# A change to a kernel

A Trainium2 kernel in raw Bass. Each change is traced through the code before it is run; then its result is given, and at the end why.

## The inputs

From the reference program:

~~~python
D_MODEL = 2048
BATCH = 1
SEQ = 256
DEPTH = 1
DEC_BATCH = 8
DEC_SEQ = 4
PAST_LEN = 256
PAGE_SIZE = 128
N_HEADS = 16
HEAD_DIM = 64
D_ATTN = N_HEADS * HEAD_DIM
D_CONV = 1024
CONV_W = 3
D_FF = ((8 * D_MODEL // 3 + 255) // 256) * 256
Q_BLOCK = 128
RMS_EPS = 1e-6
ATTN_SCALE = HEAD_DIM ** -0.5
FORGET_BIAS_INIT = 4.0
IN_SIZES = (D_ATTN, D_ATTN, D_ATTN, N_HEADS, D_CONV, D_CONV, D_CONV, D_MODEL, D_MODEL)
N_IN = sum(IN_SIZES)
kernel_name = "fox_shortconv_gated_hybrid_step"
_drawn_inputs = setup_inputs
def setup_inputs(seed: int = 0) -> dict:
    key = jax.random.key(seed)
    ks = jax.random.split(key, 24)
    n_pages = PAST_LEN // PAGE_SIZE
    n_pool = (DEC_BATCH * n_pages * 5) // 4
    nrm = lambda k, shape, s=1.0: jax.random.normal(k, shape, jnp.float32) * s
    page_table = jax.random.permutation(ks[0], n_pool)[:DEC_BATCH * n_pages]
    page_table = page_table.reshape(DEC_BATCH, n_pages).astype(jnp.int32)
    return {
        "x_prompt": nrm(ks[1], (BATCH, SEQ, D_MODEL)),
        "x_sample": nrm(ks[2], (DEC_BATCH, DEC_SEQ, D_MODEL)),
        "cache_k": nrm(ks[3], (DEPTH, n_pool, PAGE_SIZE, N_HEADS, HEAD_DIM)),
        "cache_v": nrm(ks[4], (DEPTH, n_pool, PAGE_SIZE, N_HEADS, HEAD_DIM)),
        "cache_logf": jax.nn.log_sigmoid(FORGET_BIAS_INIT + nrm(ks[5], (DEPTH, n_pool, PAGE_SIZE, N_HEADS), 0.5)),
        "state_conv": nrm(ks[6], (DEPTH, DEC_BATCH, CONV_W - 1, D_CONV)),
        "page_table": page_table,
        "c_prompt": nrm(ks[7], (BATCH, D_MODEL)),
        "c_sample": nrm(ks[8], (DEC_BATCH, D_MODEL)),
        "w_ada": nrm(ks[9], (DEPTH, D_MODEL, 6 * D_MODEL), 0.5 * D_MODEL ** -0.5),
        "b_ada": nrm(ks[10], (DEPTH, 6 * D_MODEL), 0.02),
        "g_pre1": 1.0 + nrm(ks[11], (DEPTH, D_MODEL), 0.02),
        "w_in": nrm(ks[12], (DEPTH, D_MODEL, N_IN), D_MODEL ** -0.5),
        "b_f": FORGET_BIAS_INIT + nrm(ks[13], (DEPTH, N_HEADS), 0.5),
        "w_conv": nrm(ks[14], (DEPTH, CONV_W, D_CONV), CONV_W ** -0.5),
        "w_oa": nrm(ks[15], (DEPTH, D_ATTN, D_MODEL), D_ATTN ** -0.5),
        "w_ob": nrm(ks[16], (DEPTH, D_CONV, D_MODEL), D_CONV ** -0.5),
        "w_o": nrm(ks[17], (DEPTH, D_MODEL, D_MODEL), D_MODEL ** -0.5),
        "g_post1": 1.0 + nrm(ks[18], (DEPTH, D_MODEL), 0.02),
        "g_pre2": 1.0 + nrm(ks[19], (DEPTH, D_MODEL), 0.02),
        "w_ffn_in": nrm(ks[20], (DEPTH, D_MODEL, 2 * D_FF), D_MODEL ** -0.5),
        "w_ffn_out": nrm(ks[21], (DEPTH, D_FF, D_MODEL), D_FF ** -0.5),
        "g_post2": 1.0 + nrm(ks[22], (DEPTH, D_MODEL), 0.02),
    }
def setup_inputs(seed=0):
    import zlib
    import numpy as np
    out = dict(_drawn_inputs(seed))
    spreads = {}
    factors = {'cache_logf': 8.0, 'g_post1': 8.0, 'g_pre2': 23.221, 'g_post2': 33.091}
    for name, (base, spread) in spreads.items():
        noise = np.random.default_rng([zlib.crc32(name.encode()), seed]).standard_normal(out[name].shape)
        drawn = base * np.exp(spread * noise) if base else spread * noise
        out[name] = __import__('jax').numpy.asarray(drawn.astype(out[name].dtype))
    for name, factor in factors.items():
        out[name] = (out[name] * factor).astype(out[name].dtype)
    return out
~~~

## The kernel

This version passes the check below. Parts that the changes do not touch are left out, as marked.

~~~python
from contextlib import ExitStack, contextmanager
import numpy as np
import concourse.bass as bass
import concourse.mybir as mybir
from concourse.alu_op_type import AluOpType as ALU
F32 = mybir.dt.float32
F32R = mybir.dt.float32r
I32 = mybir.dt.int32
ACT = mybir.ActivationFunctionType
AX = mybir.AxisListType
P = 128
EPS = 1e-6
# ... lines 13 to 18 left out
class Own:
    def __init__(self, eng, sem):
        self.eng, self.sem, self.n, self.turn = eng, sem, 0, 0
    def mark(self, ins):
        ins.then_inc(self.sem, 1)
        self.n += 1
    def step(self):
        self.eng.sem_inc(self.sem, 1)
        self.n += 1
    def wait(self, n=None):
        self.eng.wait_ge(self.sem, (self.n if n is None else n) + self.turn)
# ... lines 30 to 38 left out
def layer(nc, x_prompt, x_sample, cache_k, cache_v, cache_logf, state_conv, page_table, c_prompt,
# ... lines 40 to 42 left out
    _, TP, D = x_prompt.shape
    SB, ST, _ = x_sample.shape
    TS = SB * ST
    NT = TP + TS
    _, POOL, PAGE, H, DH = cache_k.shape
    NPG = page_table.shape[1]
    DA = H * DH
# ... lines 50 to 52 left out
    KT = D // P
# ... lines 54 to 56 left out
    NC = 1 + SB
    NMOD = 6
    SCALE = DH ** -0.5
    PAST = NPG * PAGE
    assert PAGE == P and NPG == 2 and DH == 64 and TP == 2 * P and CW == 3 and KT == 16
# ... lines 62 to 64 left out
    CU = CF + H
# ... lines 66 to 71 left out
    X_DVE = 10
# ... lines 73 to 116 left out
    PIECE = 2
# ... lines 118 to 128 left out
    ROW_BANK = (4, 5, 4, 5, 6, 7, 6, 7, 2, 3, 7, 2)
    KEYS = PAST + TS
    CT = KA // 2
    ctx = ExitStack()
    with ctx:
# ... lines 134 to 136 left out
        at = [base]
        def place(name, shape, dt=F32, where=None):
            size = 4 * int(np.prod(shape[1:]))
            if where is None:
                where = at[0]
                at[0] += -(-size // 32) * 32
            assert where % 32 == 0, name
            return nc.alloc_sbuf_tensor_at(name, shape, dt, offset=where)
        ident = place("ident", [P, P])
# ... lines 146 to 154 left out
        sel = place("sel", [H, KA, 2 * ST])
# ... lines 156 to 158 left out
        cq = place("cq", [H, TS])
        lf = place("lf", [H, NT])
        lfr = place("lfr", [P, 3, H])
        bf = place("bf", [H, 1])
# ... lines 163 to 166 left out
        lfc = place("lfc", [P, SB, NPG, H], where=at[0] - -(-4 * NT // 32) * 32)
# ... lines 168 to 175 left out
        R = at[0]
# ... lines 177 to 195 left out
        st_rows = place("st_rows", [SB * 2, DC], where=off_act + D * 4 + 1024)
        xn = [place(f"xn{j}", [P, SK, NT], where=o_qkv + j * SK * NT * 4) for j in range(2)]
        o = o_qkv
        z_p = place("z_p", [P, KC, CW - 1 + TP], where=o); o += KC * (CW - 1 + TP) * 4
        z_s = place("z_s", [P, KC, SB, CW - 1 + ST], where=o); o += KC * SB * (CW - 1 + ST) * 4
        u_t = place("u_t", [P, MT, NT], where=o); o += MT * NT * 4
        conv = place("conv", [P, MT, NT], where=o); o += MT * NT * 4
        acc_C = place("acc_C", [P, MT, NT], where=o - MT * NT * 4)
        acc_B = place("acc_B", [P, MT, NT], where=tail)
        acc_u1 = place("acc_u1", [P, MT, NT], where=o_qkv + 3 * B_ACT8)
        acc_C1 = place("acc_C1", [P, MT, NT], where=o_qkv + 3 * B_ACT8 + MT * NT * 4)
        acc_half = (u_t, acc_C, acc_B, acc_u1, acc_C1)
        o = o_qkv + 20480
        lfz = place("lfz", [H, NT], where=o); o += NT * 4
        lfe = place("lfe", [H, NT], where=o); o += NT * 4
        st_T = place("st_T", [P, KC, SB, 2], where=o); o += KC * SB * 2 * 4
        wf = place("wf", [P, KT, H], where=o); o += KT * H * 4
        assert o <= o_qkv + 3 * B_ACT8
        z_end = place("z_end", [P, KC, 2 + 2 * SB], where=tail)
        z_rows = place("z_rows", [2 + 2 * SB, DC], where=tail + 576)
        assert tail + 576 + DC * 4 <= top
        o_hi = place("o_hi", [P, KA, NT], F32R, where=R)
        o_lo = place("o_lo", [P, KA, NT], F32R, where=R + B_ACT8)
        k_rows = place("k_rows", [P, 3, DA], where=R)
        upto = place("upto", [P, TP], where=R + 3 * DA * 4)
        after = place("after", [P, P], where=R + 3 * DA * 4 + TP * 4)
        suf = place("suf", [P, SB, NPG, H], where=R + 3 * DA * 4 + (TP + P) * 4)
# ... lines 223 to 229 stand in the diff
        v_rows = [place("v_rows0", [P, 2, 512], where=w + KA * KEYS * 4)]
        assert KA * KEYS * 4 + 2 * 512 * 4 <= 2 * SK * SN * 4
        w = off_split + 2 * SK * SN * 4
        v_rows.append(place("v_rows1", [P, 2, 512], where=w)); w += 2 * 512 * 4
        v_new = place("v_new", [TS, DA], where=w); w += DA * 4
        pT_s = place("pT_s", [P, 3 * P], where=w); w += 3 * P * 4
        pT_p = [place(f"pT_p{j}", [P, 3 * P], where=w + j * 3 * P * 4) for j in range(2)]; w += 6 * P * 4
        s_s = place("s_s", [P, KEYS], where=w); w += KEYS * 4
        assert w <= off_split + 2 * SPLIT * SK * SN * 4, w - off_split
        w = tail
        s_p = [place(f"s_p{j}", [P, 3 * P], where=w + j * 3 * P * 4) for j in range(2)]; w += 6 * P * 4
        o_s = place("o_s", [P, 2 * P], where=w); w += 2 * P * 4
        assert w <= top
        y_hi = place("y_hi", [P, KC, NT], F32R, where=o_qkv)
        y_lo = place("y_lo", [P, KC, NT], F32R, where=o_qkv + B_ACT8)
        m_T = place("m_T", [P, KT, NT], where=o_qkv + 2 * B_ACT8)
        gate_a = place("gate_a", [P, MT, NT], where=R + 2 * B_ACT8)
        gate_b = place("gate_b", [P, MT, NT], where=R + 2 * B_ACT8 + MT * NT * 4)
        r_T = place("r_T", [P, KT, NT], where=R)
        sq4b = place("sq4b", [P, SK, NT], where=off_act + (KT - SK) * NT * 4)
        x1A = place("x1A", [P, KT, NT], where=off_act + KT * NT * 4)
        ada_o = [place(f"ada_o{s}", [P, SK, SN], where=R + KT * NT * 4 + s * SK * SN * 4) for s in range(RAW)]
        assert R + KT * NT * 4 + RAW * SK * SN * 4 <= o_qkv + 2 * B_ACT8
        ada_t = [place(f"ada_t{s}", [P, SK, SN], where=o_qkv + 2 * B_ACT8 + s * SK * SN * 4) for s in range(2)]
        ada_t += ada_o[2:4]
        assert o_qkv + 2 * B_ACT8 + 2 * SK * SN * 4 <= tail
        hid = place("hid", [P, KF, NT], where=R)
# ... lines 257 to 260 left out
        bank = [ctx.enter_context(nc.psum_tensor(f"bank{b}", [P, 512], F32)) for b in range(8)]
# ... lines 262 to 268 left out
        raw_turn, mm_turn, ada_turn, bank_turn = (sem(n) for n in (
            "raw_turn", "mm_turn", "ada_turn", "bank_turn"))
# ... lines 271 to 280 left out
        x_upd, x_early, early_lo, x_act = sem("x_upd"), sem("x_early"), sem("early_lo"), sem("x_act")
        gate_done, m_done = sem("gate_done"), sem("m_done")
        f_ps, f_z, f_ln, f_lf, lfr_ps, lfr_done, cum_ps, cum_done = (sem(n) for n in (
            "f_ps", "f_z", "f_ln", "f_lf", "lfr_ps", "lfr_done", "cum_ps", "cum_done"))
# ... lines 285 to 304 left out
        def x_copied(kt):
            return (bank_turn, kt + 1) if kt < X_DVE else (x_act, kt - X_DVE + 1)
# ... lines 307 to 323 left out
        def sample_out(e):
            rows = slice(DH * e, DH * e + DH)
# ... lines 326 to 331 left out
        def _(sp):
# ... lines 333 to 395 left out
            def load_mix(i, t):
# ... lines 397 to 408 left out
                if t in (4, 10):
                    sp.wait_ge(raw_turn, N_MIX + PER_MIX * i + t + 1)
                    sp.sem_inc(own_sp, 1)
# ... lines 412 to 490 left out
        def _(pe):
            def product(n, first, last, G, kt0, hi, lo, buf, between=None, inside=None, tiles=SK):
                pe.wait_ge(raw_turn, RAW + n + 1)
                for mt in range(MT):
# ... lines 495 to 498 left out
                    if first:
                        pe.wait_ge(bank_turn, BT + MT * G + mt + 1)
                    cols = slice(mt * P, mt * P + P)
                    for a in range(tiles):
                        acc, kt = bank[mt][:, 0:NT], kt0 + a
                        pe.matmul(acc, w_hi[buf][:, a, cols], lo[:, kt, :], start=first and a == 0, stop=False)
                        pe.matmul(acc, w_hi[buf][:, a, cols], hi[:, kt, :], start=False, stop=False)
                        mm = pe.matmul(acc, w_lo[buf][:, a, cols], hi[:, kt, :], start=False,
                                       stop=last and a == tiles - 1)
                    mm.then_inc(mm_turn, 1)
            def ada_slot(q, use, ring=ada, full=ada_full, cols=slice(0, SN)):
                pe.wait_ge(full[q], 16 * use)
                for a in range(SK):
                    mm = pe.matmul(bank[4][32 * a:32 * a + 32, 0:cols.stop - cols.start], cT[:, SK * q + a, :],
                                   ring[q % len(ring)][:, a, cols],
                                   start=q == 0, stop=q == SK - 1, tile_position=(0, 32 * a))
                mm.then_inc(ada_turn, 1)
            def ada_transpose(g, tiles=MT):
                pe.wait_ge(ada_copied, g + 2)
                pe.wait_ge(ada_mods, g + 1)
                for m in range(tiles):
                    mm = pe.transpose(bank[5][:, m * P:m * P + P], ada_sb[:, m * P:m * P + P], ident[:, :])
                mm.then_inc(ada_T, 1)
            pe.sem_inc(mm_turn, MT * SPLIT)
            pe.sem_inc(ada_turn, RAW)
            pe.sem_inc(ada_T, 1)
# ... lines 525 to 530 left out
            for kt in range(KT):
                mm = pe.transpose(bank[6][:, NC * kt:NC * (kt + 1)], c_rows[:, kt * P:kt * P + P], ident[0:NC, 0:NC])
            mm.then_inc(cT_ps, 1)
            def turn_rows_in():
                pe.wait_ge(s_rows, 16 * 7)
                nv, nb = 4 * KT + CW * KC, NMOD * KT
                pe.transpose(bank[5][:, 0:nv], vec_rows[:, :], ident[0:nv, 0:nv])
                pe.transpose(bank[5][:, P:P + nb], b_rows[:, :], ident[0:nb, 0:nb])
                for kt in range(KC):
                    mm = pe.transpose(bank[5][:, 2 * P + 2 * SB * kt:2 * P + 2 * SB * (kt + 1)],
                                      st_rows[:, kt * P:kt * P + P], ident[0:2 * SB, 0:2 * SB])
                mm.then_inc(rows_ps, 1)
            def turn_x(kt):
# ... lines 544 to 546 left out
                for b in range(3):
                    rows = min(P, NT - b * P)
                    mm = pe.transpose(bank[kt % 4][:, b * P:b * P + rows], x_rows[0:rows, b, kt * P:kt * P + P],
                                      ident[0:rows, 0:rows])
                mm.then_inc(x_ps, 1)
# ... lines 552 to 579 left out
            for b in range(3):
                rows = min(P, NT - b * P)
                mm = pe.matmul(bank[7][:, b * P:b * P + rows], ones[0:rows, 0:P], diag[0:rows, b, 0:rows],
                               start=True, stop=True)
            mm.then_inc(diag_ps, 1)
# ... lines 585 to 638 left out
                ada_beside(A_B1, t, ada)
            pe.wait_ge(s_wf, 16)
            for k0 in range(0, KT, SK):
                for part in (a_lo, a_hi):
                    for a in range(SK):
                        mm = pe.matmul(bank[6][32 * a:32 * a + H, 0:NT], wf[:, k0 + a, :],
                                       part[:, k0 + a, :].bitcast(F32), start=k0 == 0 and part is a_lo,
                                       stop=k0 == KT - SK and part is a_hi, tile_position=(0, 32 * a))
            mm.then_inc(f_ps, 1)
            def turn_z():
                pe.wait_ge(z_ready, 1)
                pe.wait_ge(f_z, 1)
                for kt in range(KC):
                    mm = pe.transpose(bank[6 + kt // 4][0:2 + 2 * SB, (kt % 4) * P:(kt % 4) * P + P],
                                      z_end[:, kt, :], ident[:, :])
                mm.then_inc(z_ps, 1)
            def turn_lf():
                pe.wait_ge(f_lf, 1)
                pe.wait_ge(z_out, 1)
                for b in range(3):
                    rows = min(P, NT - b * P)
                    mm = pe.transpose(bank[6][0:rows, H * b:H * b + H], lf[:, b * P:b * P + rows], ident[0:H, 0:H])
                mm.then_inc(lfr_ps, 1)
            def sums_of_lf():
                pe.wait_ge(sums_ready, 1)
                pe.wait_ge(lfr_done, 1)
                pe.wait_ge(s_lfc, 16 * SB * NPG)
                pages = lfc[:, :, :, :]
# ... lines 667 to 678 stand in the diff
                pe.wait_ge(rowT_a, 1)
                pe.wait_ge(rowT_d, 1)
                for s in range(SB):
                    for pg in range(NPG):
                        c0 = (s % 2) * PAST + pg * P
                        mm = pe.transpose(bank[4 + s // 2][0:H, c0:c0 + P], suf[:, s, pg, :], ident[:, :])
                mm.then_inc(sufT_ps, 1)
            def turn_rows(n):
                name, half, b = ROWS[n]
                rows = min(P, NT - b * P)
                for j in range(4):
                    mm = pe.transpose(bank[ROW_BANK[n]][0:rows, j * P:j * P + P],
                                      (kT if name == "k" else vT)[:, 4 * half + j, b * P:b * P + rows], ident[:, :])
                mm.then_inc(rowT_ps, 1)
            def turn_k(s, ns):
                j = s % 2
                if ns[0] == 0:
                    pe.wait_ge(raw_full[2 * j], 16 * (R_PAGES + NPG * (s // 2 + 1)))
                    if s > 0:
                        pe.wait_ge(sK_a, 2 * s)
                        pe.wait_ge(sK_d, 2 * s)
                    if s > 1:
                        pe.wait_ge(sP_out, s - 1)
                        pe.wait_ge(sO_sb, s - 1)
                for n in ns:
                    if n == 2:
                        pe.wait_ge(sK_a, 2 * s + 1)
                    if n == 3:
                        pe.wait_ge(sK_d, 2 * s + 1)
                    for f in range(4):
                        mm = pe.transpose(bank[4 + n % 2][:, f * P:f * P + P], raw[2 * j][:, n, f * P:f * P + P],
                                          ident[:, :])
                    mm.then_inc(sK_ps, 1)
            def first_rows(mt):
# ... lines 713 to 718 left out
                if mt == 3:
                    pe.wait_ge(bank_turn, BT + MT * (G_QKV + 4))
                    turn_rows(6)
                    turn_rows(7)
            for u in range(QKV):
                t = u % PER_HALF
                product(N_QKV + u, t % 4 == 0, t % 4 == 3, G_QKV + u // 4, SK * (t % 4), a_hi, a_lo, u % SPLIT,
                        None, first_rows if u == QKV - 1 else None)
                if u in ADA_AT:
                    ada_group(A_QKV + ADA_AT.index(u))
                if u - 1 in ADA_AT:
                    ada_transpose(A_QKV + ADA_AT.index(u - 1))
                if u == 0:
                    turn_z()
                if u == 3:
                    turn_lf()
                if u == 19:
                    sums_of_lf()
                    pe.wait_ge(ada_copied, ADA_MAIN + 1)
                    pe.wait_ge(ada_mods, ADA_MAIN + 1)
                    pe.wait_ge(bank_turn, BT + MT * (G_QKV + 3))
                    turn_rows(0)
                    turn_rows(1)
                if u == 20:
                    turn_suf()
                if u == 21:
                    pe.wait_ge(sufT_done, 1)
                    pe.wait_ge(bank_turn, BT + MT * (G_QKV + 6))
                    for n in range(2, 6):
                        turn_rows(n)
            def scores(s):
                if s >= SB:
                    return
# ... lines 752 to 761 stand in the diff
                              tile_position=(DH * j, 0), skip_group_check=True)
                for j in range(2):
                    rows = slice(DH * j, DH * j + DH)
                    pe.matmul(bank[j][:, P:3 * P], qT[rows, s, P:TP], kT[rows, s, 0:TP], start=False, stop=True,
                              tile_position=(DH * j, 0), skip_group_check=True).then_inc(S_ps, 1)
            def turn_p(s, j):
                pe.wait_ge(S_norm, 2 * s + j + 1)
                if s > 0:
                    pe.wait_ge(PT_out, 2 * s + j - 1)
                for b in range(3):
                    mm = pe.transpose(bank[(2, 7)[j]][:, b * P:b * P + P], s_p[j][:, b * P:b * P + P], ident[:, :])
                mm.then_inc(PT_ps, 1)
            def pair_out(s):
                pe.wait_ge(PT_out, 2 * s + 2)
                if s > 0:
                    pe.wait_ge(O_lo, s)
                v, c0 = v_rows[s // 4], s % 4 * P
                for j in range(2):
                    pe.matmul(bank[3][DH * j:DH * j + DH, 0:TP], v[:, 0, c0 + DH * j:c0 + DH * j + DH],
                              pT_p[j][:, 0:TP], start=True, stop=False, tile_position=(0, DH * j))
                for j in range(2):
                    mm = pe.matmul(bank[3][DH * j:DH * j + DH, P:TP], v[:, 1, c0 + DH * j:c0 + DH * j + DH],
                                   pT_p[j][:, TP:3 * P], start=False, stop=True, tile_position=(0, DH * j))
                mm.then_inc(O_ps, 1)
            def sample_scores(s):
                j = s % 2
                pe.wait_ge(sK_a, 2 * s + 2)
# ... lines 789 to 795 left out
                for c in range(CT):
                    pe.matmul(bank[6][32 * c:32 * c + 32, 0:KEYS], selq[:, c, :], cumk[:, s, :], start=True, stop=False,
                              tile_position=(0, 32 * c))
                for r in range(2):
                    for c in range(CT):
                        mm = pe.matmul(bank[6][32 * c:32 * c + 32, 0:KEYS], q_bd[:, c, 32 * r:32 * r + 32],
                                       KTs[j][:, 2 * c + r, :], start=False, stop=r == 1, tile_position=(0, 32 * c))
                mm.then_inc(sS_ps, 1)
            def turn_s(s):
# ... lines 805 to 809 left out
                for pg in range(2):
                    pe.transpose(bank[4][:, pg * P:pg * P + P], s_s[:, pg * P:pg * P + P], ident[:, :])
                pe.transpose(bank[4][0:TS, PAST:PAST + P], s_s[:, PAST:KEYS], ident[:, :]).then_inc(sP_ps, 1)
            def sample_values(s):
# ... lines 814 to 820 left out
                for blk in range(3):
                    for c in range(CT):
                        acc, cols = bank[5][32 * c:32 * c + 32, 0:TP], slice(blk * P + 32 * c, blk * P + 32 * c + 32)
# ... lines 824 to 827 left out
                        mm = pe.matmul(acc, lhs, rhs, start=blk == 0, stop=blk == 2, tile_position=(0, 32 * c),
                                       skip_group_check=True)
                mm.then_inc(page_used, 1)
            def turn_o(s):
# ... lines 832 to 838 left out
                pe.transpose(bank[6][:, 0:P], o_s[:, 0:P], ident[:, :])
                pe.transpose(bank[6][:, 2 * P - 2 * ST:3 * P - 2 * ST], o_s[:, P:2 * P], ident[:, :]).then_inc(sOT, 1)
            pe.wait_ge(bank_turn, BT + MT * G_MIX + 2)
# ... lines 842 to 846 left out
            pe.wait_ge(bank_turn, BT + MT * (G_MIX + 1))
# ... lines 848 to 922 left out
            for p in range(PIECES):
                pe.wait_ge(sq_done, Q_X1 + p + 1)
                for a in range(PIECE):
                    mm = pe.matmul(bank[7][:, 0:NT], ones[:, 0:P], (sq4, sq4b)[p // 2 % 2][:, PIECE * (p % 2) + a, :],
                                   start=False, stop=p == PIECES - 1 and a == PIECE - 1)
                mm.then_inc(ms_ps, 1)
# ... lines 929 to 957 left out
            for c in range(4):
                pe.wait_ge(x_upd, 4 + 2 * c + 2)
                for b in range(3):
# ... lines 961 to 963 left out
                    for j in range(4):
                        mm = pe.transpose(bank[n % 4][0:rows, j * P:j * P + P],
                                          xT[:, 4 * c + j, b * P:b * P + rows], ident[:, :])
                    mm.then_inc(y_ps, 1)
                    n += 1
        @block.scalar
        def _(act):
            own = Own(act, own_act)
            act.sem_inc(ada_copied, 1)
# ... lines 973 to 1035 left out
            def first_round(n):
                if n == 2 * EARLY:
                    act.wait_ge(bank_turn, BT + MT * (G_UCB + n + 1))
                for mt in range(MT):
                    groups_done(N_UCB + n, mt)
                    nc.scalar.copy(acc_half[round_of(n)[0]][:, mt, :], bank[mt][:, 0:NT]).then_inc(bank_turn, 1)
            first_root()
            for kt in range(X_DVE, KT):
                act.wait_ge(x_ps, kt + 1)
                nc.scalar.copy(xT[:, kt, :], bank[kt % 4][:, 0:NT]).then_inc(x_act, 1)
# ... lines 1046 to 1078 left out
            act.dma_start(wf[:, :, :], w_in[0, :, CF:CF + H].rearrange("(k p) n -> p k n", p=P)).then_inc(s_wf, 16)
# ... lines 1080 to 1087 left out
            for mt in range(MT):
                groups_done(N_B1 + SK - 1, mt)
                nc.scalar.copy(yT[:, MT + mt, :], bank[mt][:, 0:NT]).then_inc(bank_turn, 1)
# ... lines 1091 to 1095 left out
            def evict(u, mt):
# ... lines 1097 to 1099 left out
                if t // 4 == 0:
                    nc.scalar.mul(dst, bank[mt][:, 0:NT], SCALE).then_inc(bank_turn, 1)
                else:
                    nc.scalar.copy(dst, bank[mt][:, 0:NT]).then_inc(bank_turn, 1)
# ... lines 1104 to 1113 left out
            for u in range(QKV):
# ... lines 1115 to 1121 left out
                if u == 21:
                    act.wait_ge(sufT_ps, 1)
                    act.wait_ge(fixed, 1)
                    for b in range(4):
                        ins = nc.scalar.copy(cumk[0:H, 2 * b:2 * b + 2, 0:PAST],
                                             bank[4 + b][0:H, :].rearrange("p (s n) -> p s n", s=2))
# ... lines 1128 to 1230 left out
            def mix_turn(i, last, first=False):
                for t in range(PER_MIX):
# ... lines 1233 to 1241 left out
                    if t in (3, 9):
                        if t == 9:
                            act.wait_ge(m_done, i + 1)
                        for mt in range(MT):
                            groups_done(n, mt)
                            nc.scalar.activation((gate_a if t == 3 else gate_b)[:, mt, :], bank[mt][:, 0:NT],
                                                 ACT.Sigmoid).then_inc(bank_turn, 1)
# ... lines 1249 to 1255 left out
            def gated(dst, n, i, done):
                for mt in range(MT):
# ... lines 1258 to 1264 left out
                    nc.scalar.copy(dst[:, kt, TP:NT].rearrange("p a n -> p (a n)"),
                                   bank[mt][:, TP:NT]).then_inc(bank_turn, 1)
# ... lines 1267 to 1312 left out
            def f1_turn(i, ga=None, first=False, last=False):
                for t in range(PER_F1):
# ... lines 1315 to 1321 left out
                    if t == 3:
                        act.wait_ge(bank_turn, BT + MT * (G_F1 + 2 * i + 1))
# ... lines 1324 to 1334 left out
            def split_f1(t):
                act.wait_ge(mm_turn, MT * (SPLIT + N_F2 + t - RAW + 1))
                if t < 2:
                    act.wait_ge(bank_turn, BT + MT * (G_F1 + 2 * (t + 1) + 1))
# ... lines 1339 to 1363 left out
        def _(dve):
            own = Own(dve, own_dve)
            tt, ts, stt = nc.vector.tensor_tensor, nc.vector.tensor_scalar, nc.vector.scalar_tensor_tensor
            def split_lo(n, s, buf):
                dve.wait_ge(hi_done, n + 1)
                tt(w_lo[buf][:, :, :], raw[s][:, :, :], w_hi[buf][:, :, :].bitcast(F32),
                   ALU.subtract).then_inc(raw_turn, 1)
# ... lines 1371 to 1374 left out
            def cond(tile, k0, kts):
                return tile[:, k0:k0 + kts, 1:NC].unsqueeze(3).broadcast_to([P, kts, SB, ST])
            dve.sem_inc(raw_turn, RAW)
            dve.sem_inc(m_done, 1)
            dve.sem_inc(sqr_done, MT)
            dve.sem_inc(ada_mods, 1)
# ... lines 1381 to 1384 left out
            tt(cT[:, :, 0:NC], bank[6][:, 0:KT * NC].rearrange("p (k r) -> p k r", k=KT), c_sig[:, :, :],
               ALU.mult).then_inc(cT_ready, 1)
# ... lines 1387 to 1393 left out
            def copy_x(kt):
                dve.wait_ge(x_ps, kt + 1)
                nc.vector.tensor_copy(xT[:, kt, :], bank[kt % 4][:, 0:NT]).then_inc(bank_turn, 1)
            def refine_root(n):
                dve.wait_ge(root_done, n)
                own.wait()
                own.mark(tt(sq4[:, 0, :], sq4[:, 1, :], rstd[:, :], ALU.mult))
                own.wait()
                own.mark(tt(sq4[:, 0, :], sq4[:, 0, :], rstd[:, :], ALU.mult))
                own.wait()
                stt(rstd[:, :], sq4[:, 0, :], 1.5, rstd[:, :], ALU.add, ALU.mult).then_inc(rstd_ready, 1)
                dve.wait_ge(rstd_ready, n)
            def first_root():
                dve.wait_ge(sumsq_done, 4)
                ts(small[:, 0:3], small[:, 12:15], 1.0 / D, EPS, ALU.mult, ALU.add).then_inc(ms_done, 1)
                dve.wait_ge(root_done, 1)
                own.mark(tt(small[:, 6:9], small[:, 0:3], small[:, 3:6], ALU.mult))
                own.wait()
                own.mark(tt(small[:, 6:9], small[:, 6:9], small[:, 3:6], ALU.mult))
                own.wait()
                own.mark(ts(small[:, 6:9], small[:, 6:9], -0.5, 1.5, ALU.mult, ALU.add))
                own.wait()
                own.mark(tt(small[:, 6:9], small[:, 6:9], small[:, 3:6], ALU.mult))
                own.wait()
                for b in range(3):
                    ins = ts(diag[:, b, :], ident[:, :], small[:, 6 + b:7 + b], None, ALU.mult)
# ... lines 1420 to 1424 left out
            def inverse_root(n, sums):
                dve.wait_ge(ms_ps, sums)
                dve.wait_ge(ms_done, n)
                own.mark(ts(sq4[:, 1, :], bank[7][:, 0:NT], -0.5 / D, None, ALU.mult))
# ... lines 1429 to 1434 left out
            def add_bias(lo_, hi_):
                own.mark(tt(mods[:, lo_:hi_, :], mods[:, lo_:hi_, :],
                            bT[:, lo_:hi_].unsqueeze(2).broadcast_to([P, hi_ - lo_, NC]), ALU.add))
                own.wait()
            def scaled(dst, g0, part, plus, k0=0, k1=KT):
                own.mark(stt(dst[:, k0:k1, :], mods[:, part * KT + k0:part * KT + k1, :], plus,
                             vecT[:, g0 + k0:g0 + k1].unsqueeze(2).broadcast_to([P, k1 - k0, NC]), ALU.add, ALU.mult))
                own.wait()
            def split_act_lo(n, src, kt, hi, lo, kd):
                dve.wait_ge(act_hi, n + 1)
                tt(lo[:, kd:kd + SK, :], src[:, bass.ds(kt, SK), :], hi[:, kd:kd + SK, :].bitcast(F32),
                   ALU.subtract).then_inc(act_lo, 1)
            def prepare_scale(visit, c, a0=0, a1=SK):
# ... lines 1448 to 1451 left out
                for a in range(a0, a1):
                    own.mark(stt(xn[c % 2][:, a, 0:TP], xT[:, SK * c + a, 0:TP], modA[:, SK * c + a, 0:1],
                                 rstd[:, 0:TP], ALU.mult, ALU.mult))
                v = xn[c % 2][:, a0:a1, TP:NT]
                own.mark(tt(v, xT[:, k0:k1, TP:NT], rstd[:, TP:NT].unsqueeze(1).broadcast_to([P, a1 - a0, TS]),
                            ALU.mult))
                own.wait()
                v = seqs(v, a1 - a0)
                own.mark(tt(v, v, cond(modA, k0, a1 - a0), ALU.mult))
# ... lines 1461 to 1472 left out
            def h_lo(c, h=None):
                k0 = SK * c
                for a0 in range(0, SK, PIECE) if h is None else (PIECE * h,):
                    dve.wait_ge(act_hi, (SK * c + a0) // PIECE + 1)
                    for a in range(a0, a0 + PIECE):
                        stt(a_lo[:, k0 + a, 0:TP], xn[c % 2][:, a, 0:TP], mods[:, k0 + a, 0:1],
                            a_hi[:, k0 + a, 0:TP].bitcast(F32), ALU.add, ALU.subtract)
                    ins = tt(a_lo[:, k0 + a0:k0 + a0 + PIECE, TP:NT], xn[c % 2][:, a0:a0 + PIECE, TP:NT],
                             a_hi[:, k0 + a0:k0 + a0 + PIECE, TP:NT].bitcast(F32), ALU.subtract)
                ins.then_inc(early_lo if h == 0 else act_lo, 1)
            def add_first(v):
                add_ada(v, SPARE + (v - SPARE) // 2 + SK * (1 - v % 2))
            def add_early(v):
                dve.wait_ge(ada_T, v + 2)
                src = bank[5][:, 0:HALF * P].rearrange("p (m j r) -> p m r j", m=HALF, j=4)[:, :, 0:NC, :]
                k0 = KT * (1 - v % 2) + v // 2 * HALF
                nc.vector.tensor_reduce(mods[:, k0:k0 + HALF, :], src, AX.X, ALU.add).then_inc(ada_mods, 1)
            def split_round(n):
                if n >= 2 * EARLY:
                    split_lo(N_UCB + n, n % RAW, n % SPLIT)
                    return
                dve.wait_ge(hi_done, N_UCB + n + 1)
                tt(w_lo[n % SPLIT][:, 0:HALF, :], raw[n % RAW][:, 0:HALF, :],
                   w_hi[n % SPLIT][:, 0:HALF, :].bitcast(F32), ALU.subtract).then_inc(raw_turn, 1)
            def later_round(n):
                dst = acc_half[round_of(n)[0]]
                if n in (EARLY, 2 * EARLY + 1):
                    dve.wait_ge(bank_turn, BT + MT * (G_UCB + n + 1))
                for mt in range(MT):
                    groups_done(N_UCB + n, mt)
                    tt(dst[:, mt, :], bank[mt][:, 0:NT], dst[:, mt, :], ALU.add).then_inc(bank_turn, 1)
            for kt in range(X_DVE):
# ... lines 1505 to 1515 stand in the diff
            h_lo(0, 0)
            split_round(1)
            split_round(2)
            add_early(2)
            prepare_scale(2, 0, HALF, SK)
            split_round(3)
            add_early(3)
            prepare_shift(3, 0, HALF, SK)
            h_lo(0, 1)
            for n in range(EARLY, 2 * EARLY):
                split_round(n)
                if n > EARLY:
                    later_round(n - 1)
            split_round(2 * EARLY)
            later_round(2 * EARLY - 1)
            add_first(4)
            prepare_scale(4, 1)
            split_round(2 * EARLY + 1)
            add_first(5)
            prepare_shift(5, 1)
            h_lo(1)
            split_round(2 * EARLY + 2)
            for c in (1, 2):
                n = EARLY + CUT * c
                later_round(n)
                split_round(n + 2)
                later_round(n + 1)
# ... lines 1543 to 1558 left out
            def make_z(half, u, C, n):
                dve.wait_ge(bank_turn, BT + MT * (G_UCB + n + 2))
                own.wait()
                for mt in range(MT):
                    kt = MT * half + mt
                    own.mark(tt(z_p[:, kt, CW - 1:CW - 1 + TP], C[:, mt, 0:TP], u[:, mt, 0:TP], ALU.mult))
                    own.mark(tt(z_s[:, kt, :, CW - 1:CW - 1 + ST], C[:, mt, TP:NT].rearrange("p (s t) -> p s t", s=SB),
                                u[:, mt, TP:NT].rearrange("p (s t) -> p s t", s=SB), ALU.mult))
                own.wait()
            def conv_taps(kt, mt, wc):
# ... lines 1569 to 1574 left out
                own.mark(ts(c_p, zp0, wc(0), None, ALU.mult))
                own.mark(ts(c_s, zs0, wc(0), None, ALU.mult))
                for tap in (1, 2):
                    zp, zs = z_at(tap)
                    own.wait()
                    own.mark(stt(c_p, zp, wc(tap), c_p, ALU.mult, ALU.add))
                    own.mark(stt(c_s, zs, wc(tap), c_s, ALU.mult, ALU.add))
# ... lines 1582 to 1596 left out
            dve.sem_inc(z_made, 1)
# ... lines 1598 to 1605 left out
            for mt in range(MT):
                own.mark(tt(yT[:, mt, :], acc_B[:, mt, :], conv[:, mt, :], ALU.mult))
# ... lines 1608 to 1615 left out
            own.mark(ts(lfz[:, :], bank[6][0:H, 0:NT], bf[:, 0:1], None, ALU.add))
            for a in range(1, SK):
                own.wait()
                own.mark(tt(lfz[:, :], bank[6][32 * a:32 * a + H, 0:NT], lfz[:, :], ALU.add))
            own.wait()
            own.mark(ts(lfe[:, :], lfz[:, :], -1.0, None, ALU.mult))
            own.wait()
            tt(lfe[:, :], lfe[:, :], lfz[:, :], ALU.min).then_inc(f_z, 1)
            dve.wait_ge(f_ln, 1)
            stt(lf[:, :], lfz[:, :], 0.0, lfe[:, :], ALU.min, ALU.subtract).then_inc(f_lf, 1)
            def copy_z():
                dve.wait_ge(z_ps, 1)
                own.mark(nc.vector.tensor_copy(z_rows[:, 0:512], bank[6][0:2 + 2 * SB, :]))
                nc.vector.tensor_copy(z_rows[:, 512:DC], bank[7][0:2 + 2 * SB, :]).then_inc(z_out, 1)
            def copy_lf():
                dve.wait_ge(lfr_ps, 1)
                for b in range(3):
                    rows = min(P, NT - b * P)
                    ins = nc.vector.tensor_copy(lfr[0:rows, b, :], bank[6][0:rows, H * b:H * b + H])
                ins.then_inc(lfr_done, 1)
            def new_sums():
                lfs = lf[:, TP:NT].rearrange("p (s t) -> p s t", s=SB)
                cqs = cq[:, :].rearrange("p (s t) -> p s t", s=SB)
                own.mark(nc.vector.tensor_copy(cqs[:, :, 0:1], lfs[:, :, 0:1]))
                for t in range(1, ST):
                    own.wait()
                    own.mark(tt(cqs[:, :, t:t + 1], cqs[:, :, t - 1:t], lfs[:, :, t:t + 1], ALU.add))
                own.wait()
            def copy_sums():
                dve.wait_ge(suf_ps, 1)
# ... lines 1646 to 1654 stand in the diff
                    own.mark(ts(cumk[0:H, s, PAST + ST * s:PAST + ST * s + ST], cq[:, at_], -1.0, None, ALU.mult))
                own.wait()
                dve.sem_inc(cum_done, 1)
            def copy_KT(s, n):
                if s >= SB:
                    return
                dve.wait_ge(sK_ps, 4 * s + n + 1)
                if s == 0:
                    groups_done(N_QKV + QKV - 2, MT - 1)
                if s == 1:
                    dve.wait_ge(rowT_ps, len(ROWS))
                if s > 1:
                    dve.wait_ge(sS_ps, s - 1)
                nc.vector.tensor_copy(KTs[s % 2][:, 4:8, (n // 2) * P:(n // 2) * P + P],
                                      bank[5][:, :].rearrange("p (f n) -> p f n", f=4)).then_inc(sK_d, 1)
            for u in range(QKV):
                n = N_QKV + u
                if u < QKV - 1:
                    split_lo(n + 1, (u + 1) % RAW, (u + 1) % SPLIT)
                if u < 2:
                    conv_tile(1, 2 * u)
                    conv_tile(1, 2 * u + 1)
                if u == 2:
                    dve.wait_ge(bank_turn, BT + MT * (G_B1 + 2))
                    own.wait()
                    for mt in range(MT):
                        ins = tt(yT[:, MT + mt, :], yT[:, MT + mt, :], conv[:, mt, :], ALU.mult)
# ... lines 1682 to 1704 left out
            def max_head(s, j):
# ... lines 1706 to 1717 left out
                ts(small[:, 4 * j:4 * j + 2], small[:, 4 * j:4 * j + 2], -1.0, None, ALU.mult).then_inc(S_max, 1)
            def norm_head(s, j):
# ... lines 1720 to 1722 left out
                own.mark(ts(s_p[j][:, 0:P], s_p[j][:, 0:P], small[:, 4 * j + 2:4 * j + 3], None, ALU.mult))
                ts(s_p[j][:, P:3 * P], s_p[j][:, P:3 * P], small[:, 4 * j + 3:4 * j + 4], None,
                   ALU.mult).then_inc(S_norm, 1)
            def max_sample(s):
# ... lines 1727 to 1729 left out
                ts(small[:, 8:9], small[:, 8:9], -1.0, None, ALU.mult).then_inc(sS_max, 1)
            def norm_sample(s):
# ... lines 1732 to 1734 left out
                ts(s_s[:, :], s_s[:, :], small[:, 9:10], None, ALU.mult).then_inc(sS_norm, 1)
            def pair_lo(s):
# ... lines 1737 to 1739 left out
                tt(o_lo[:, s, 0:TP], bank[3][:, 0:TP], o_hi[:, s, 0:TP].bitcast(F32), ALU.subtract).then_inc(O_lo, 1)
            def sample_lo(s):
# ... lines 1742 to 1744 left out
                for e in range(2):
                    rows, src = sample_out(e)
                    ins = tt(sample_cols(o_lo, rows, s), src, sample_cols(o_hi, rows, s).bitcast(F32), ALU.subtract)
# ... lines 1748 to 1773 left out
            def mix_turn(i, last, first=False):
                for t in range(PER_MIX):
# ... lines 1776 to 1782 left out
                    if t == 5:
                        for mt in range(MT):
                            groups_done(n, mt)
                            tt(m_T[:, bass.ds(MT * i + mt, 1), :].rearrange("p a n -> p (a n)"), bank[mt][:, 0:NT],
                               gate_a[:, mt, :], ALU.mult).then_inc(bank_turn, 1)
# ... lines 1788 to 1790 left out
                    if t == 11:
                        for mt in range(MT):
                            groups_done(n, mt)
                            tt(gate_b[:, mt, :], bank[mt][:, 0:NT], gate_b[:, mt, :], ALU.mult).then_inc(bank_turn, 1)
                        dve.wait_ge(bank_turn, BT + MT * (G_MIX + 4 * i + 3 + 2))
# ... lines 1796 to 1805 left out
            def gate_samples(dst, c):
                v = seqs(dst[:, SK * c:SK * c + SK, TP:NT], SK)
                own.mark(tt(v, v, cond(modG, SK * c, SK), ALU.mult))
# ... lines 1809 to 1822 left out
            for t in range(PER_O):
                split_lo(N_O + PER_O * i + t + 1, (t + 1) % RAW, (t + 1) % SPLIT)
                if t == 1:
# ... lines 1826 to 1828 left out
                    dve.wait_ge(bank_turn, BT + MT * (G_O + i + 1))
# ... lines 1830 to 1835 left out
            def add_normed(src, done, before_last):
                def times(p):
# ... lines 1838 to 1842 left out
                    own.mark(tt(v, v, rstd[:, :].unsqueeze(1).broadcast_to([P, PIECE, NT]), ALU.mult))
# ... lines 1844 to 1851 left out
            def h2_lo(p):
                k0 = PIECE * p
                dve.wait_ge(act_hi, H_HI + 6 + p + 1)
                for kt in range(k0, k0 + PIECE):
                    stt(a_lo[:, kt, 0:TP], x1A[:, kt, 0:TP], mods[:, 3 * KT + kt, 0:1],
                        a_hi[:, kt, 0:TP].bitcast(F32), ALU.add, ALU.subtract)
                ins = tt(a_lo[:, k0:k0 + PIECE, TP:NT], x1A[:, k0:k0 + PIECE, TP:NT],
                         a_hi[:, k0:k0 + PIECE, TP:NT].bitcast(F32), ALU.subtract)
                if p % 2:
                    ins.then_inc(act_lo, 1)
            def last_r():
                dve.wait_ge(bank_turn, BT + MT * (G_F1 + 1))
# ... lines 1864 to 1867 left out
            for c in range(4):
                v = seqs(x1A[:, SK * c:SK * c + SK, TP:NT], SK)
                own.mark(tt(v, seqs(xT[:, SK * c:SK * c + SK, TP:NT], SK), cond(modA, SK * c, SK), ALU.mult))
            inverse_root(3, M_X1 + PIECES)
            own.wait()
            def h2_times_rstd(p):
# ... lines 1874 to 1876 left out
                own.mark(tt(v, v, rstd[:, :].unsqueeze(1).broadcast_to([P, PIECE, NT]), ALU.mult))
                own.wait()
                v = x1A[:, k0:k0 + PIECE, TP:NT].rearrange("p k (s t) -> p k s t", s=SB)
                tt(v, v, mods[:, 3 * KT + k0:3 * KT + k0 + PIECE, 1:NC].unsqueeze(3).broadcast_to(
# ... lines 1881 to 1886 left out
            def f1_turn(i, first=False, last=False, ga=None):
                for t in range(PER_F1):
# ... lines 1889 to 1902 left out
                    if t == 3:
                        for mt in range(MT):
                            dve.wait_ge(gate_done, MT * i + mt + 1)
                            tt(sg[:, mt, :], bank[mt][:, 0:NT], sg[:, mt, :], ALU.mult).then_inc(bank_turn, 1)
# ... lines 1907 to 1909 left out
                    if t == 7:
                        for mt in range(MT):
                            groups_done(n, mt)
                            tt(hid[:, bass.ds(MT * i + mt, 1), :].rearrange("p a n -> p (a n)"),
                               bank[mt][:, 0:NT], sg[:, mt, :], ALU.mult).then_inc(bank_turn, 1)
# ... lines 1915 to 1924 left out
            def gate_f(g):
                dve.wait_ge(bank_turn, BT + MT * (G_F2 + g + 2))
# ... lines 1927 to 1936 left out
            def last_f():
                dve.wait_ge(bank_turn, BT + MT * (G_END + 1))
# ... lines 1939 to 1943 left out
        def _(pool):
            own = Own(pool, own_pool)
            g = nc.gpsimd
            own.mark(g.memset(ident[:, :], 0.0))
# ... lines 1948 to 1954 left out
            g.affine_select(out=ident[:, :], in_=ident[:, :], compare_op=ALU.not_equal, fill=1.0, base=0,
# ... lines 1956 to 1967 left out
            own.mark(g.tensor_copy(selq[0:H, :, 0:4 * ST], sel[:, :, :].rearrange("h (c r) x -> h c (r x)", r=2)))
            g.tensor_copy(selq[32:32 + ST, :, 0:4 * ST], sel4[:, :, :].rearrange("u a t -> u (a t)").unsqueeze(1)
                          .broadcast_to([ST, CT, 4 * ST])).then_inc(pool_sel, 1)
# ... lines 1971 to 1981 left out
            for b in range(2):
                pool.dma_start(logf_prompt[0, 0, b * P:b * P + P, :], lfr[:, b, :]).then_inc(s_out, 16)
            pool.dma_start(logf_sample[0].rearrange("s t h -> (s t) h"), lfr[0:TS, 2, :]).then_inc(s_out, 16)
            pool.wait_ge(pool_sel, 1)
            pool.wait_ge(ada_turn, RAW + SK * ADA_MAIN)
            own.mark(g.memset(upto[:, :], 1.0))
            own.mark(g.memset(after[:, :], 1.0))
            own.wait()
            own.mark(g.affine_select(out=upto[:, 0:P], in_=upto[:, 0:P], compare_op=ALU.is_ge, fill=0.0, base=0,
# ... lines 1991 to 1996 left out
            own.mark(g.memset(cumk[0:H, :, PAST:KEYS], MASKED))
# ... lines 1998 to 2000 left out
            pool.sem_inc(fixed, 1)
            def samples_q(s):
                if s > 0:
                    pool.wait_ge(sS_ps, s)
                for e in range(2):
                    rows = slice(DH * e, DH * e + DH)
# ... lines 2007 to 2009 left out
            pool.wait_ge(bank_turn, BT + MT * (G_QKV + 5))
# ... lines 2011 to 2030 left out
def kernel(**inputs):
# ... lines 2032 to 2040 left out
    SB, ST, _ = arrays["in_x_sample"].shape
    L, _, _, H, DH = arrays["in_cache_k"].shape
    _, _, CP, DC = arrays["in_state_conv"].shape
    outs = [(B, T, D), (SB, ST, D), (L, B, T, H, DH), (L, B, T, H, DH), (L, B, T, H), (L, B, CP, DC),
            (L, SB, ST, H, DH), (L, SB, ST, H, DH), (L, SB, ST, H), (L, SB, CP, DC)]
# ... lines 2046 to 2050 left out
~~~

## The check

Each version is built for the chip and then run in the instruction-level simulator with its race detector on. The run must end, and the outputs must be finite and agree with the reference within bounds. A version can fail by a data race, a semaphore race, a deadlock, NaN or inf, wrong values, a read of memory that it has not written, or a refusal by the build. The simulator fills memory that was never written with NaN and refuses most reads of bytes that still belong to an earlier tile.

## Change 1, to the kernel above

~~~diff
--- before.py
+++ after.py
@@ -223,7 +223,8 @@
         w = R + 2 * B_ACT8
         cumk = place("cumk", [32 + ST, SB, KEYS], where=w); w += SB * KEYS * 4
         q_bd = place("q_bd", [P, CT, 80], where=w); w += CT * 80 * 4
-        ncum = place("ncum", [DH + H, 3 * P], where=w); w += 3 * P * 4
+        ncum = place("ncum", [DH + H, 3 * P], F32R, where=w); w += 3 * P * 4
+        pick = place("pick", [DH + H, H], F32R, where=w); w += H * 4
         assert w <= o_qkv, (w, o_qkv)
         w = off_split
         KTs = [place(f"KTs{j}", [P, KA, KEYS], where=x) for j, x in ((0, w), (1, o_qkv + 2 * B_ACT8))]
@@ -667,12 +668,9 @@
                 acc = bank[7][:, 0:SB * NPG * H].rearrange("p (s g h) -> p s g h", s=SB, g=NPG)
                 pe.matmul(acc, after[:, :], pages, start=True, stop=False)
                 pe.matmul(acc[:, :, 0, :], ones[:, 0:P], pages[:, :, 1, :], start=False, stop=True).then_inc(suf_ps, 1)
-                for p0 in (0, DH):
-                    acc = bank[6][p0:p0 + H, :]
-                    pe.matmul(acc[:, 0:TP], lfr[:, 0, :], upto[:, :], start=True, stop=False, tile_position=(0, p0))
-                    mm = pe.matmul(acc[:, P:TP], lfr[:, 1, :], upto[:, 0:P], start=False, stop=True,
-                                   tile_position=(0, p0))
-                mm.then_inc(cum_ps, 1)
+                acc = bank[6][0:H, :]
+                pe.matmul(acc[:, 0:TP], lfr[:, 0, :], upto[:, :], start=True, stop=False)
+                pe.matmul(acc[:, P:TP], lfr[:, 1, :], upto[:, 0:P], start=False, stop=True).then_inc(cum_ps, 1)
             def turn_suf():
                 pe.wait_ge(suf_done, 1)
                 pe.wait_ge(cum_done, 1)
@@ -752,10 +750,9 @@
                 if s > 0:
                     pe.wait_ge(S_max, 2 * s)
                 for j in range(2):
-                    r0 = DH * j
-                    pick = ident[r0:r0 + H, r0 + 2 * s + j:r0 + 2 * s + j + 1].broadcast_to([H, P])
-                    pe.matmul(bank[j][:, 0:3 * P], pick, ncum[r0:r0 + H, :], start=True, stop=False,
-                              tile_position=(r0, 0), skip_group_check=True)
+                    h = 2 * s + j
+                    pe.matmul(bank[j][:, 0:3 * P], pick[:, h:h + 1].broadcast_to([DH + H, P]), ncum[:, :],
+                              start=True, stop=False, skip_group_check=True)
                 for j in range(2):
                     rows = slice(DH * j, DH * j + DH)
                     pe.matmul(bank[j][:, 0:P], qT[rows, s, 0:P], kT[rows, s, 0:P], start=False, stop=True,
@@ -1505,11 +1502,11 @@
                 copy_x(kt)
             first_root()
             copy_rows_in()
-            dve.wait_ge(x_act, KT - X_DVE)
-            dve.sem_inc(bank_turn, KT - X_DVE)
             add_early(0)
             first_rstd()
             prepare_scale(0, 0, 0, HALF)
+            dve.wait_ge(x_act, KT - X_DVE)
+            dve.sem_inc(bank_turn, KT - X_DVE)
             split_round(0)
             add_early(1)
             prepare_shift(1, 0, 0, HALF)
@@ -1646,9 +1643,16 @@
                 nc.vector.tensor_copy(suf[:, :, :, :], bank[7][:, 0:SB * NPG * H].rearrange(
                     "p (s g h) -> p s g h", s=SB, g=NPG)).then_inc(suf_done, 1)
                 dve.wait_ge(cum_ps, 1)
-                for p0 in (0, DH):
-                    own.mark(ts(ncum[p0:p0 + H, 0:P], bank[6][p0:p0 + H, 0:P], -1.0, None, ALU.mult))
-                    own.mark(ts(ncum[p0:p0 + H, P:3 * P], bank[6][p0:p0 + H, 0:TP], -1.0, None, ALU.mult))
+                own.mark(nc.vector.memset(ncum[:, :].bitcast(F32), 0.0))
+                own.mark(nc.vector.tensor_copy(pick[:, :], ident[0:DH + H, 0:H]))
+                own.wait()
+                own.mark(nc.vector.tensor_copy(pick[DH:DH + H, :], ident[DH:DH + H, DH:DH + H]))
+                for c0, c1 in ((0, 0), (P, 0), (TP, P)):
+                    own.mark(ts(ncum[0:H, c0:c0 + P], bank[6][0:H, c1:c1 + P], -1.0, None, ALU.mult))
+                own.wait()
+                for c0, c1 in ((0, 0), (P, 0), (TP, P)):
+                    own.mark(stt(ncum[DH:DH + H, c0:c0 + P], bank[6][0:H, c1:c1 + P], -1.0,
+                                 ncum[0:H, c0:c0 + P].bitcast(F32), ALU.mult, ALU.subtract))
                 dve.wait_ge(fixed, 1)
                 for s in range(SB):
                     at_ = slice(ST * s, ST * s + ST)
~~~

### Trace

1. The hunks in order.
   - Placement: `ncum` becomes F32R at the same size. A new `pick` [80, 16] F32R follows it, adding 64 bytes per partition before `assert w <= o_qkv`.
   - `sums_of_lf`: two column-tiled copies of the cumulative sum (bank 6 rows 0 and 64) become one, rows 0..15. `cum_ps` is still raised once.
   - `scores`: the per-head selector from `ident` with K=16 becomes `pick` with K=80 against all of `ncum`, into banks 0 and 1.
   - DVE prologue: the `x_act` wait and the `bank_turn` increment of 6 move below `prepare_scale(0, 0, 0, HALF)`.
   - `copy_sums`: `ncum` is zeroed, `pick` is built, high parts go to rows 0..15 and low parts to rows 64..79.

2. Does the extra 64 bytes break the assert? KA = 1024/128 = 8, so CT = 4. B_ACT8 is named like an 8-tile activation, and `w` starts at R + 2*B_ACT8. `cumk` takes 8*288*4 = 9216, `q_bd` 4*80*4 = 1280, `ncum` 1536 and `pick` 64, which is 12096 in all. With 8*288*4 = 9216 for B_ACT8, the end is R + 30528. A surviving assert says `R + KT * NT * 4 + RAW * SK * SN * 4 <= o_qkv + 2 * B_ACT8`. KT*NT*4 = 18432. `ada_o[2:4]` supplies two slots, so RAW is at least 4, and SK = 4 with SN at least 512 gives 32768. Hence o_qkv is at least R + 51200 - 18432 = R + 32768. The sum fits with 2240 bytes or more to spare.

3. Do the 64 bytes of `pick` hit another live tile? `gate_b` ends at R + 2*B_ACT8 + 9216, below them. `ada_o[1]` and `hid` cover both `ncum` and `pick`, and both are last read in the same PE instructions, so whatever orders reuse of `ncum` orders `pick`. Placements at lines 177 to 195 are left out; no printed early tile separates the two.

4. Is the single sum equivalent? `pe.matmul(acc[:, 0:TP], lfr[:, 0, :], upto[:, :], start=True, stop=False)` has K=128, M=16, N=256. The second adds columns 128..255 from `lfr[:, 1, :]` with start=False, where the first has set the bits. Rows 64..79 of bank 6 lose their writer; their only printed reader for this sum was the removed `p0 = DH` trip. `cum_ps` sits on the last matmul, and matmuls complete in program order, so one increment covers both.

5. DVE order in `copy_sums`. After `cum_ps`, the memset zeroes rows 0..79 and the first copy puts `ident[0:80, 0:16]` in `pick`: identity in rows 0..15, zero in 16..79. Both are marked, then `own.wait()`. The second copy overwrites rows 64..79 with `ident[64:80, 64:80]`, an identity. So column h of `pick` holds 1.0 at rows h and 64+h only. `ident` is already read by DVE in `first_root`, much earlier.

6. The high parts use column pairs (0,0), (128,0), (256,128): `ncum` 0..127 from bank columns 0..127, 128..255 from 0..127, 256..383 from 128..255. The removed code copied 0:128 and then 128:384 from 0:256, the same map. These writes follow the wait that covers the memset. Another `own.wait()` stands before the low parts read them, which matters because the DVE drain alone does not make a same-engine read safe, as the Trainium skill's VectorE page says. That one closes.

7. Is the sign of the low part right? `stt(..., -1.0, ncum[0:H...], ALU.mult, ALU.subtract)` gives (-cum) - hi. Then hi + lo = -cum up to the rounding of lo. This is the split used for `w_hi` and `w_lo`, so F32R costs no meaningful precision, and 1.0 in `pick` is exact.

8. Operand legality of those instructions: one PSUM input (bank 6, row 0), one SBUF input (row 0) and an SBUF output at row 64. Only one tensor comes from PSUM, so the two-PSUM-input trap does not arise. Starting partitions 0 and 64 differ between input and output; `tt(lfz[:, :], bank[6][32 * a:32 * a + H, 0:NT], ...)` already moves rows across quadrants. The memset goes through an F32 view, where zero has the same bits in both formats; the Trainium skill does not say whether a builder would object to an F32 writer of an F32R operand.

9. Does PE see finished bytes? After the low parts come the `cumk` writes, `own.wait()` and `dve.sem_inc(cum_done, 1)`. The wait counts all new marks (2+1+3+3 = 9), since `self.n` is counted by `mark`. `turn_suf` waits `cum_done` at u == 20, ahead of every `scores` call on the same queue. The same wait keeps the transposes into bank 6 behind the last DVE read. Rows 16..63 were zeroed, so K=80 meets no NaN.

10. `scores`, first trip s = 0: j = 0 picks column 0, j = 1 column 1; s = 3 gives 6 and 7; s = 7 gives 14 and 15. All lie inside 16 columns. The stationary [80, 128] has zero step as before, and the output is 384 fp32, 1536 bytes, within a bank. Operands are F32R on both sides.

11. Could the K=80 matmul and the row-tiled products collide in one bank? For bank 1, the full-height pick matmul is followed by q·k of j = 0 into bank 0 and then q·k at row tile 64. The first occupies rows of both later tiles, so it shares array rows with each rather than running on a disjoint row tile. The two half tiles write different banks. The accumulations use start=False behind a start that covered all 384 columns.

12. Moved wait. Could the delay deadlock? `bank_turn` has 10 from `copy_x`. `x_copied(kt)` uses `bank_turn` only for kt < 10, at values up to 10, and `x_act` afterward, so `turn_x` never needs the six. A product waits `raw_turn` at RAW + n + 1 first, raised by `split_round(0)`, which stood after `prepare_scale` before and still does. So no printed product could start earlier. `add_early(0)` needs `ada_T` = 2, from `ada_transpose`, which waits `ada_copied` and `ada_mods` only.

13. Does anything crossed need the wait? `prepare_scale(0, 0, 0, HALF)` reads xT tiles 0 and up, below HALF, copied by DVE itself. Tiles 10..15 are read later, after the new position. No other printed increment of `bank_turn` can fall between, since ACT's first one needs a product. Lines 552 to 579 and `first_rstd` are left out and are not relied on.

14. Weighing: no fault was found. The riskiest new access is PE reading all 80 rows of `ncum` and `pick`; it is closed by the memset, the full-height copy and `own.wait()` before `cum_done`. What remains is a possible refusal of the F32-written zeros in an F32R operand. The forecast is a pass.

Verdict before the run: it passes the check (chance of passing: 82 in 100).

### Result

The version passed the check. It also gave the right result on a Trainium2 chip.

## Why change 1 passed

A near version failed with a data race:

~~~text
PsumBankConflict: PSUM bank conflict (core 0): PE WRITE(bank1) and the earlier PE WRITE(bank1) both use PSUM bank 1, partitions 0-31, and nothing orders them: the earlier instruction is PE instruction #2892 and engine PE is only synchronized with PE instructions through #2854. PSUM collision: two Tensor Engine matmuls from different row tiles (stationary operands at SBUF partitions 0 and 64, tiling mode 64x128) write the same PSUM bank quadrant (partitions 0-127 and 0-127) without ordering. The PE array runs different row tiles of one tiling mode concurrently; on trn2 this is NRT error 1004 (PSUM_COLLISION) at 4 or more fp32 columns per matmul and silently wrong sums at 1-2 columns.
[cut]
~~~

From that version to this one:

~~~diff
--- before.py
+++ after.py
@@ -224,6 +224,6 @@
         cumk = place("cumk", [32 + ST, SB, KEYS], where=w); w += SB * KEYS * 4
         q_bd = place("q_bd", [P, CT, 80], where=w); w += CT * 80 * 4
-        ncum = place("ncum", [32 + H, 3 * P], F32R, where=w); w += 3 * P * 4
-        pick = place("pick", [32 + H, H], F32R, where=w); w += H * 4
+        ncum = place("ncum", [DH + H, 3 * P], F32R, where=w); w += 3 * P * 4
+        pick = place("pick", [DH + H, H], F32R, where=w); w += H * 4
         assert w <= o_qkv, (w, o_qkv)
         w = off_split
@@ -752,5 +752,5 @@
                 for j in range(2):
                     h = 2 * s + j
-                    pe.matmul(bank[j][:, 0:3 * P], pick[:, h:h + 1].broadcast_to([32 + H, P]), ncum[:, :],
+                    pe.matmul(bank[j][:, 0:3 * P], pick[:, h:h + 1].broadcast_to([DH + H, P]), ncum[:, :],
                               start=True, stop=False, skip_group_check=True)
                 for j in range(2):
@@ -1645,12 +1645,12 @@
                 dve.wait_ge(cum_ps, 1)
                 own.mark(nc.vector.memset(ncum[:, :].bitcast(F32), 0.0))
-                own.mark(nc.vector.tensor_copy(pick[:, :], ident[0:32 + H, 0:H]))
-                own.wait()
-                own.mark(nc.vector.tensor_copy(pick[32:32 + H, :], ident[32:32 + H, 32:32 + H]))
+                own.mark(nc.vector.tensor_copy(pick[:, :], ident[0:DH + H, 0:H]))
+                own.wait()
+                own.mark(nc.vector.tensor_copy(pick[DH:DH + H, :], ident[DH:DH + H, DH:DH + H]))
                 for c0, c1 in ((0, 0), (P, 0), (TP, P)):
                     own.mark(ts(ncum[0:H, c0:c0 + P], bank[6][0:H, c1:c1 + P], -1.0, None, ALU.mult))
                 own.wait()
                 for c0, c1 in ((0, 0), (P, 0), (TP, P)):
-                    own.mark(stt(ncum[32:32 + H, c0:c0 + P], bank[6][0:H, c1:c1 + P], -1.0,
+                    own.mark(stt(ncum[DH:DH + H, c0:c0 + P], bank[6][0:H, c1:c1 + P], -1.0,
                                  ncum[0:H, c0:c0 + P].bitcast(F32), ALU.mult, ALU.subtract))
                 dve.wait_ge(fixed, 1)
~~~

The easiest place to break is bank 1 in `scores`. The selector matmul with start=True writes `bank[j][:, 0:3 * P]` from stationary partition 0. The products of j = 1 then write the same bank with `tile_position=(DH * j, 0)`, row tile 64, and no wait lies between them.

The line that keeps it right is `pick[:, h:h + 1].broadcast_to([DH + H, P])`. Its contraction is 80 rows, more than a 64-row tile holds, so the selector uses the full array height and shares rows with both half tiles.

In the near version the contraction was `32 + H`, 48 rows, which fits a 64-row tile. The message names that mode, 64x128, with stationary operands at partitions 0 and 64 and bank 1. The pair is therefore the j = 1 selector and a j = 1 product; which of the two products is not stated. Bank 0 was spared because its selector and both its products sit at row 0.

The deciding rule is in the message and in the Trainium skill's PSUM page: different row tiles of one tiling mode must not write one bank quadrant unordered. The kernel before the change placed each selector at `r0 = DH * j`, the same starting row as its product. The near version on a chip: not run.

The trace in hindsight. The forecast was right. Step 11 decided it: it asked about exactly this pair and closed it because the 80-row selector "occupies rows of both later tiles". It did not say that a selector short enough for a 64-row tile and in the same tiling mode as the products, such as 48 rows, would break it, and step 14 gave the riskiest place to the 80-row read instead.

The recount holds: 9216 + 1280 + 1536 + 64 = 12096, at least 2240 bytes to spare, and 2 + 1 + 3 + 3 = 9 marks.

Step 12 partly rests on left-out lines: the waits in `turn_x` and the early transposes behind `ada_T` are not printed. The result settles the doubt in step 8: the build accepts the F32 memset of an F32R tile, and the chip run was right. It also shows the moved `x_act` wait does no harm.

To carry over. When a change alters the contraction height of a matmul that opens a PSUM bank which row-tiled matmuls then accumulate into, work out its row tile: if it fits a tile disjoint from theirs in the same tiling mode, the unordered writes collide.
